# Forward pass of conditioned feed-forward, mLSTM, HGRN, gated-linear and differential-attention layers

A Trainium2 kernel in Tile, and a series of changes to it. Each change is traced through the code, then its result is given.

The kernel keeps 512 tokens of width 1024 on chip and runs feed-forward layers, a mixer of mLSTM and HGRN heads, a gated linear attention layer and a differential attention layer in sequence. Projection weights arrive by DMA and are split into high and low parts, and the tensor engine forms each product with them from three matmuls that accumulate in PSUM. One PSUM tile `PS` covers all eight banks; `ps(role)` hands out banks in turn from the table that `banks` selected. The scalar and vector engines move results from PSUM into fixed SBUF buffers such as `ym`, or into the rotating `tmp` tiles. Tracked reads and writes of tiles order the engines in code order, and `chained` and `act` add edges for accumulation order and activation tables.

## The inputs

The reference program's inputs, by name, type and shape:

~~~text
x: float32 [1, 512, 1024]
c: float32 [1, 1024]
ada_w: float32 [1, 1024, 9216]
ada_b: float32 [1, 9216]
ffn1_pre_g: float32 [1, 1024]
ffn1_post_g: float32 [1, 1024]
ffn1_w_gate: float32 [1, 1024, 2816]
ffn1_w_up: float32 [1, 1024, 2816]
ffn1_w_down: float32 [1, 2816, 1024]
mix_pre_g: float32 [1, 1024]
mix_post_g: float32 [1, 1024]
w_in: float32 [1, 1024, 4104]
mlstm_conv_w: float32 [1, 4, 1024]
mlstm_conv_b: float32 [1, 1024]
mlstm_gate_b: float32 [1, 8]
mlstm_norm_g: float32 [1, 512]
hgrn_lb_logits: float32 [2, 512]
hgrn_norm_g: float32 [1, 512]
w_out: float32 [1, 1024, 1024]
ffn2_pre_g: float32 [1, 1024]
ffn2_post_g: float32 [1, 1024]
ffn2_w_gate: float32 [1, 1024, 2816]
ffn2_w_up: float32 [1, 1024, 2816]
ffn2_w_down: float32 [1, 2816, 1024]
c_2: float32 [1, 1024]
positions_2: int32 [1, 512]
ada_w_2: float32 [2, 1024, 6144]
ada_b_2: float32 [2, 6144]
norm_g_2: float32 [2, 2, 1024]
mlp_w1_2: float32 [2, 1024, 4096]
mlp_w2_2: float32 [2, 4096, 1024]
gla_w_in_2: float32 [1, 1024, 3088]
gla_w_a2_2: float32 [1, 16, 512]
gla_b_a_2: float32 [1, 512]
gla_b_r_2: float32 [1, 1024]
gla_norm_g_2: float32 [1, 256]
gla_w_o_2: float32 [1, 1024, 1024]
diff_w_in_2: float32 [1, 1024, 3072]
diff_lambda_2: float32 [1, 4, 64]
diff_subln_g_2: float32 [1, 128]
diff_w_o_2: float32 [1, 1024, 1024]
final_g_2: float32 [1024]
~~~

## The kernel

This version passes the check below. Parts that the changes do not touch are left out, as marked.

~~~python
import math
from contextlib import ExitStack
import concourse.bass as bass
import concourse.bass_isa as bass_isa
import concourse.tile as tile
from concourse import mybir
from concourse._compat import with_exitstack
from concourse.masks import make_identity
F32 = mybir.dt.float32
F32R = mybir.dt.float32r
I32 = mybir.dt.int32
U8 = mybir.dt.uint8
BF16 = mybir.dt.bfloat16
AF = mybir.ActivationFunctionType
ALU = mybir.AluOpType
AX = mybir.AxisListType
T = 512
D = 1024
KD = 8
EPS = 1e-6
NEG = -1e30
FULL = (0, T)
HALVES = ((0, 256), (256, 256))
NW = 6
NRAW = 2
NTMP = 6
NSM = 28
BG = {"ffn": 8.0, "mix": 16.0}
@with_exitstack
def kernel_body(ctx: ExitStack, tc: tile.TileContext, a: dict, out: bass.AP):
    nc = tc.nc
    V, S, G, PE = nc.vector, nc.scalar, nc.gpsimd, nc.tensor
    const = ctx.enter_context(tc.tile_pool(name="const", bufs=1))
    wp = ctx.enter_context(tc.tile_pool(name="wp", bufs=NW))
    rawp = ctx.enter_context(tc.tile_pool(name="rawp", bufs=NRAW))
    tp = ctx.enter_context(tc.tile_pool(name="tp", bufs=1))
    pp = ctx.enter_context(tc.tile_pool(name="pp", bufs=1, space=bass.MemoryType.PSUM))
    FFN_BANKS = {"pj": (0, 1, 2, 3, 4, 5), "pt": (6, 7)}
    MIX_BANKS = {"pj": (0, 1, 2), "pt": (3, 4), "po": (5,), "pd": (6,), "hp": (5, 6), "pc": (7,)}
    DIFF_BANKS = {"pj": (0, 1), "tr": (2,), "po": (3,), "sc": (4, 6)}
    DIFF_IN_BANKS = {"pj": (0, 1, 2, 3)}
    OUT_BANKS = {"pj": (0, 1, 2, 3), "pt": (4, 5, 6, 7)}
    roles = [FFN_BANKS]
    turn = {}
    def banks(r):
        roles[0] = r
    PS = pp.tile([128, 8 * 512], F32, tag="PS", name="PS")
    def ps(role="pt", n=1):
        bs = roles[0][role]
        i = turn.get(bs, 0)
        turn[bs] = i + 1
        b = bs[i % len(bs)]
        return PS[:, b * 512:b * 512 + n * 512]
    fixed = {}
    def sl(tag, dt=F32, w=512):
        if tag in fixed:
            t = fixed[tag][dt == F32R]
            return (t if dt in (F32, F32R) else t.bitcast(dt))[:, 0:w]
        return tp.tile([128, w], dt, tag=tag, name=tag, bufs=1)
    def tl(dt=F32, w=512):
        return tp.tile([128, w], dt, tag="tmp", name="tmp", bufs=NTMP)
    def sm(w, tag="sm", bufs=NSM):
        return tp.tile([128, w], F32, tag=tag, name=tag, bufs=bufs)
    def ct(shape, name, dt=F32):
        return const.tile(shape, dt, tag=name, name=name)
# ... lines 66 to 70 left out
    def chained():
        last = []
        def f(ins):
            if last:
                tc.add_manual_dep(ins.ins, last[-1].ins.name,
                                  mybir.DependencyInfo(mybir.DependencyClass.NoSync, mybir.DependencyReason.DATA),
                                  reason="psum accumulation order")
            last.append(ins)
        return f
    TABLES = {AF.Exp: "natural_log_exp_and_others", AF.Ln: "natural_log_exp_and_others", AF.Silu: "silu_and_others",
              AF.Sin: "silu_and_others", AF.Sigmoid: "sigmoid_and_others"}
    table = [None, None, []]
    def after(ins, first):
        tc.add_manual_dep(ins.ins, first.ins.name,
                          mybir.DependencyInfo(mybir.DependencyClass.NoSync, mybir.DependencyReason.DATA),
                          reason="activation table")
    def act(out, in_, func, **kw):
        name = TABLES.get(func)
        if name and name != table[0]:
            load = S.preload_act_table_set(name)
            for ins in table[2]:
                after(load, ins)
            table[:] = name, load, []
        ins = S.activation(out, in_, func, **kw)
        if name:
            after(ins, table[1])
            table[2].append(ins)
        return ins
    def region(name, w):
        o = -(-nc._sbuf_addr_for_side("left") // 32) * 32
        nc.alloc_sbuf_tensor(name, [128, w], F32)
        made = {}
        def at(c0, n, dt):
            t = f"{name}{'f' if dt == F32 else 'r'}{c0}_{n}"
            if t not in made:
                made[t] = nc.alloc_sbuf_tensor_at(t, [128, n], dt, offset=o + 4 * c0).ap()
            return made[t]
        return at
    XB = region("XB", 16 * 512 + 32)
    o_ = 0
    for i in range(16):
        w_ = 520 if 4 <= i < 8 else 512
        fixed[f"xb{i}"] = XB(o_, w_, F32), XB(o_, w_, F32R)
        o_ += w_
    XA = region("XA", 16 * 512)
# ... lines 116 to 118 left out
    Y = const.tile([128, 8 * 512], F32, tag="Y", name="Y")
    for i in range(4):
        fixed[f"y{i}"] = Y[:, i * 1024:i * 1024 + 1024], None
    RS = const.tile([128, 4 * 512], F32, tag="RS", name="RS")
# ... lines 123 to 155 left out
    ]]
    def flat(ap):
        r = len(ap.shape)
        names = "abcd"[: r - 1]
# ... lines 160 to 173 left out
    h = const.tile([128, 4, D], F32, tag="h", name="h")
# ... lines 175 to 178 left out
    def ada_steps(w, c0, sc, bias, name, post=None, f=1.0):
        st = {}
        def step(half, kk):
            if kk == 0:
                st["acc"] = tp.tile([128, 512], F32, tag="acc", name="acc", bufs=1)
            acc = st["acc"]
            c = c0 + half * 512
            raw = rawp.tile([128, 2, 512], F32, tag="araw", name="araw", bufs=2)
# ... lines 187 to 201 left out
            if row:
                hs = slice(half * 512, half * 512 + 512)
                rt = rawp.tile([128, 2, 512], F32, tag="araw", name="araw", bufs=2)
# ... lines 205 to 229 left out
    def phase(steps, pace):
        assert not jobs
        jobs.extend(steps)
        clk[1] = clk[0]
        clk[2] = pace
    def mod(name):
        while name not in mods:
            bg()
        return mods[name]
    def col1(j):
        b = cols["ada_b1"][:, j * 8:j * 8 + 8] if j < 2 else cols["ada_b2"][:, (j - 2) * 8:(j - 1) * 8]
        return ada_steps(a["ada_w"][0], j * 1024, silu_c, b, f"mod{j}")
    def row1(j, post, f):
        return ada_steps(a["ada_w"][0], j * 1024, silu_c, a["ada_b"][0, j * 1024:(j + 1) * 1024], f"mod{j}", post, f)
    def col2(l, j):
        b = cols["ada_b_2"][:, (l * 6 + j) * 8:(l * 6 + j + 1) * 8]
        return ada_steps(a["ada_w_2"][l], j * 1024, silu_c2, b, f"mod{l}_{j}")
    def row2(l, j):
        return ada_steps(a["ada_w_2"][l], j * 1024, silu_c2, a["ada_b_2"][l, j * 1024:(j + 1) * 1024], f"mod{l}_{j}")
    def scale_col(sc, g, name):
        r = ct([128, KD], name)
        V.scalar_tensor_tensor(r, sc, 1.0, g, op0=ALU.add, op1=ALU.mult)
        return r
# ... lines 253 to 255 left out
    def group(w, k0, kn, c0, cn, uc=128):
        raw = rawp.tile([128, kn, cn], F32, tag="raw", name="raw")
        nc.sync.dma_start(raw, w[k0 * 128:(k0 + kn) * 128, c0:c0 + cn].rearrange("(k p) c -> p k c", p=128))
        units = []
        for u in range(cn // uc):
            wt = wp.tile([128, 2, kn, uc], F32R, tag="w", name="w")
            parts2(wt, raw[:, :, u * uc:(u + 1) * uc])
            units.append(wt)
        return units
    def group_k(w, k0, kn, c0, cn, uk):
        units = []
        step = 2048 // cn
        for r0 in range(0, kn, step):
            n = min(step, kn - r0)
            raw = rawp.tile([128, n, cn], F32, tag="raw", name="raw")
            nc.sync.dma_start(raw, w[(k0 + r0) * 128:(k0 + r0 + n) * 128, c0:c0 + cn]
                              .rearrange("(k p) c -> p k c", p=128))
            for u in range(0, n, uk):
                m = min(uk, n - u)
                wt = wp.tile([128, 2, m, cn], F32R, tag="w", name="w")
# ... lines 276 to 288 left out
    def tm(p, wts, X, blk):
        s = blk * 128
        n = 0
        last = sum(wt.shape[2] for wt in wts) - 1
        work(0.65 * (last + 1) * wts[0].shape[3] / 512)
        for wt in wts:
            for k in range(wt.shape[2]):
                xh, xl = X[n]
                PE.matmul(p, lhsT=xh[:, s:s + 128], rhs=wt[:, 0, k, :], start=n == 0, stop=False)
                PE.matmul(p, lhsT=xh[:, s:s + 128], rhs=wt[:, 1, k, :], start=False, stop=False)
                PE.matmul(p, lhsT=xl[:, s:s + 128], rhs=wt[:, 0, k, :], start=False, stop=n == last)
                n += 1
    def pair(bank, i):
        return sl(f"{bank}{2 * i}", F32R), sl(f"{bank}{2 * i + 1}", F32R)
    def new_X(bank):
        return [pair(bank, k) for k in range(KD)]
    def new_y():
        return [sl(f"y{b}", w=D) for b in range(4)]
    def powr(ms, w=1):
        r = sm(8)[:, 0:w]
        G.tensor_tensor(r, ms, mhalf[:, 0:w], op=ALU.pow)
        return r
    def rstd(ssum, n, w=1):
        ms = sm(8)[:, 0:w]
        V.tensor_scalar(ms, ssum, 1.0 / n, EPS, op0=ALU.mult, op1=ALU.add)
        return powr(ms, w)
    C2 = (slice(0, 512), slice(512, 1024))
    class Sums:
        def __init__(self, j):
            self.t, self.j, self.n = sm(8).rearrange("p (c b) -> p c b", b=4), j, 0
# ... lines 319 to 331 left out
    def halves(t):
        return t.rearrange("p (a b) -> p a b", a=2)
    def to_X(X, y, A, sh, half, role="pt"):
        for kp in range(4):
            p = ps(role)
# ... lines 337 to 356 left out
        def __init__(self, row, X, A, sh):
            self.row, self.X, self.A, self.sh = row, X, A, sh
# ... lines 359 to 378 left out
        def __init__(self, row, X, A, sh):
            self.row, self.X, self.A, self.sh = row, X, A, sh
# ... lines 381 to 401 left out
    def second_half(w, k0, X, y1, y, end):
        wts = [group_k(w, k0, len(X), c * 512, 512, 2) for c in range(2)]
        for half in range(2):
            for c in (1, 0):
                for blk in (2 * half, 2 * half + 1):
                    p = ps("pj")
                    tm(p, wts[c], X, blk)
                    if end.early is None:
                        t = y[blk][:, C2[c]]
                        V.tensor_tensor(halves(t), y1[blk][c], halves(p), op=ALU.add)
                        p = t
                    end.part(y, blk, c, p)
            end.done(y, half)
    def ffn(X, w1, w2, wd, parts, bank, end, wgs=None):
        first = wgs is not None
        wgs = wgs or {}
        def hidden(f, span, hx):
            s, n = span
            i, c = divmod(f, 2)
            if w2 is not None and i == 1:
                i, c = -f, 0
            if i not in wgs:
                c0, n_ = (f * 128, 128) if i < 0 else (i * 256, 256)
                wgs[i] = (group(w1, 0, KD, c0, n_), group(w2, 0, KD, c0, n_) if w2 is not None else None)
            g1, g2 = wgs[i]
            p1 = ps("pj")
            fm(p1[:, 0:n], g1[c], X, span)
            t = tl()
            if w2 is not None:
                p2 = ps("pj")
                fm(p2[:, 0:n], g2[c], X, span)
                act(t[:, 0:n], p1[:, 0:n], AF.Silu)
                V.tensor_tensor(t[:, 0:n], t[:, 0:n], p2[:, 0:n], op=ALU.mult)
                act(hx[0][:, s:s + n], t[:, 0:n], AF.Copy)
            else:
                act(t[:, 0:n], p1[:, 0:n], AF.Relu)
                act(hx[0][:, s:s + n], t[:, 0:n], AF.Square)
                V.tensor_tensor(t[:, 0:n], t[:, 0:n], t[:, 0:n], op=ALU.mult)
            V.tensor_tensor(hx[1][:, s:s + n], t[:, 0:n], hx[0][:, s:s + n].bitcast(F32), op=ALU.subtract)
        f0 = 0
        y = new_y()
        ahead = 0
        for pi, P in enumerate(parts):
            hx = [pair(bank, (f0 + i) % 8) for i in range(P)]
            nsplit = ahead
            if pi == 0 and not first:
                nsplit = 3 if w2 is not None else 6
                for span in HALVES:
                    for ff in range(nsplit):
                        hidden(ff, span, hx[ff])
            for ff in range(nsplit, P):
                hidden(f0 + ff, FULL, hx[ff])
            ahead = min(2, 8 - P)
            if pi < len(parts) - 1:
                for i in range(ahead):
                    hidden(f0 + P + i, FULL, pair(bank, (f0 + P + i) % 8))
            if pi < len(parts) - 1:
                for c in range(2):
                    wts = group_k(wd, f0, P, c * 512, 512, 2)
                    for blk in range(4):
                        p = ps("pj")
                        tm(p, wts, hx, blk)
                        if pi == 0:
                            act(y[blk][:, C2[c]], p, AF.Copy)
                        else:
                            V.tensor_tensor(y[blk][:, C2[c]], y[blk][:, C2[c]], p, op=ALU.add)
                        if pi == len(parts) - 2 and end.early is not None:
                            end.early(blk, c, y[blk][:, C2[c]])
            else:
                second_half(wd, f0, hx, [[halves(t[:, cs]) for cs in C2] for t in y], y, end)
            f0 += P
    def tm_full(w, X, c0, sink):
        wt = group_k(w, 0, KD, c0, 512, 2)
        for blk in range(4):
            p = ps("pj")
            tm(p, wt, X, blk)
            sink(blk, p)
    def ffn1_group(c0, n):
        return [group(a[w][0], 0, KD, c0, n) for w in ("ffn1_w_gate", "ffn1_w_up")]
    aw = a["ada_w"][0].rearrange("(k p) c -> p k c", p=128)
    sh1, A1, b1 = ct([128, KD], "sh1"), ct([128, KD], "Am1"), ct([128, KD], "b1")
    V.tensor_scalar(b1, cols["ada_b1"][:, 8:16], 1.0, None, op0=ALU.add)
    acc2 = tp.tile([128, 512], F32, tag="acc", name="acc", bufs=1)
    def start_raw(m):
        raw = XB(m % 4 * 2048, 2048, F32).rearrange("p (k c) -> p k c", c=256)
        for j in range(2):
            nc.sync.dma_start(raw[:, :, j * 128:(j + 1) * 128], aw[:, :, (1 - j) * 1024 + m * 128:(1 - j) * 1024 + m * 128 + 128])
        return raw
    def start_x(m, raw):
# ... lines 491 to 495 left out
        for j in range(2):
            PE.matmul(p[:, j:j + 1], lhsT=acc[:, j * 128:(j + 1) * 128], rhs=one_c, start=True, stop=True)
        ms = slice(m, m + 1)
        V.scalar_tensor_tensor(A1[:, ms], p[:, 0:1], b1[:, ms], cols["ffn1_pre_g"][:, ms], op0=ALU.add, op1=ALU.mult)
        V.tensor_tensor(sh1[:, ms], p[:, 1:2], cols["ada_b1"][:, ms], op=ALU.add)
# ... lines 501 to 503 left out
        v = sp("v")
        act(v, p, AF.Identity, scale=A1[:, ms], bias=sh1[:, ms])
        act(X[m][0], v, AF.Copy)
        V.tensor_tensor(X[m][1], v, X[m][0].bitcast(F32), op=ALU.subtract)
    raws = []
    for blk in range(4):
        nc.sync.dma_start(h[:, blk, :], a["x"][0, blk * 128:(blk + 1) * 128, :])
    X = new_X("xa")
# ... lines 512 to 530 left out
    for i, items in enumerate(rows):
        load_cols(items, nc.sync, f"cols{i + 1}")
    merge_g = ct([128, 8], "merge_g")
    V.tensor_copy(merge_g[:, 0:4], cols["merge_g"])
    V.tensor_copy(merge_g[:, 4:8], cols["hnorm_g"])
    silu_c2 = ct([128, 8], "silu_c2")
    act(silu_c2, cols["c_2"], AF.Silu)
    ng = cols["norm_g_2"]
    def lz(f):
        got = []
        def g():
            if not got:
                got.append(f())
            return got[0]
        return g
    def scaled(name, g, out_name):
        return lz(lambda: scale_col(mod(name), g, out_name))
    def moded(name):
        return lambda: mod(name)
    phase(row1(2, a["ffn1_post_g"][0], 0.5) + col1(4) + col1(3) + col1(7) + col1(6), BG["ffn"])
    Xm = new_X("xa")
    ffn(X, a["ffn1_w_gate"][0], a["ffn1_w_up"][0], a["ffn1_w_down"][0], (6,8,8), "xb",
        PostEnd(moded("mod2"), Xm, scaled("mod4", cols["mix_pre_g"], "A2"), moded("mod3")), wgs1)
    phase(row1(5, a["mix_post_g"][0], 1.0), BG["mix"])
    banks(MIX_BANKS)
    lmask = {}
    for b in (1, 2, 4, 8, 16, 32, 64):
        nb = 64 // b
        m = tl()[:, 0:128].rearrange("p (a e b) -> p a e b", e=2, b=b)
        G.memset(m, 0.0)
        G.memset(m[:, :, 1, :], 1.0)
        G.affine_select(out=m, in_=m, pattern=[[-2 * b, nb], [0, 2], [0, b]], compare_op=ALU.is_ge, fill=0.0,
                        base=0, channel_multiplier=1)
# ... lines 564 to 569 left out
        elif b == 16:
            top = mf
        else:
            V.tensor_tensor(top, top, mf, op=ALU.add)
    lmask[16] = ct([128, 128], "lm16", U8)
# ... lines 575 to 603 left out
    def proj2(c0, X, w):
        wt = group(w, 0, KD, c0, 256)
        r = []
        for c in range(2):
            p = ps("pj")
            fm(p, wt[c], X, FULL)
            r.append(p)
        return r
    def fm_split(w, X, c0s, sink):
        wts = [group(w, 0, KD, c0, 256) for c0 in c0s]
        for span in HALVES:
            for u, wt in enumerate(wts):
                for c in range(2):
                    p = ps("pj")
                    fm(p[:, 0:256], wt[c], X, span)
                    sink(u, c, span, p[:, 0:256])
    def head_X(X, k, gain):
        p = ps("pj")
        for c in range(4):
            PE.transpose(p[:, c * 128:(c + 1) * 128], ym[c][:, k * 128:(k + 1) * 128], ident)
        act(X[0], p, AF.Copy, scale=gain)
        V.scalar_tensor_tensor(X[1], p, gain, X[0].bitcast(F32), op0=ALU.mult, op1=ALU.subtract)
    def kept():
        v = XA(0, 2048, F32).rearrange("p (n t) -> p n t", t=512)
        return [(v[:, 2 * (b % 2):2 * (b % 2) + 2, b // 2 * 256:b // 2 * 256 + 256], halves(ym[b][:, C2[1]]))
                for b in range(4)]
    def first_half(w, k0, c, X, y1, early=None):
        wts = group_k(w, k0, 4, c * 512, 512, 2)
        for blk in range(4):
            p = ps("pj")
            tm(p, wts, X, blk)
            if early is not None:
                early(blk, c, p)
            else:
                act(y1[blk][c], halves(p), AF.Copy)
    def gate_into(cs, fn, bias=None):
        def sink(blk, p):
            if bias is not None:
                V.tensor_tensor(ym[blk][:, cs], p, bias[:, cs], op=ALU.add)
            else:
                act(ym[blk][:, cs], p, AF.Copy)
        return sink
    def gates_on(cs, fn):
        for blk in range(4):
            act(ym[blk][:, cs], ym[blk][:, cs], fn)
    def c4(t):
        return t.rearrange("p (c l) -> p c l", l=128)
    def chunk_scan(dst, src, np_=128):
        for c in range(4):
            cs = slice(c * 128, (c + 1) * 128)
            V.tensor_tensor_scan(dst[0:np_, cs], ones[0:np_, :], src[0:np_, cs], 0.0, op0=ALU.mult, op1=ALU.add)
    def transpose4(src):
        pt = ps()
        for c in range(4):
            PE.transpose(pt[:, c * 128:(c + 1) * 128], src[:, c * 128:(c + 1) * 128], ident)
        return pt
    ym = new_y()
    def head_sums(srcs):
        ss = sm(8)[:, 0:4]
        for c in range(4):
            junk = tl(BF16, w=D)
            act(junk[:, 0:srcs[c].shape[1]], srcs[c], AF.Square, accum_out=ss[:, c:c + 1])
        return ss
    def norm_into(srcs, r, c0):
        n = srcs[0].shape[1]
        for c in range(4):
            g = ym[c][:, c0:c0 + n]
            V.scalar_tensor_tensor(g, srcs[c], r[:, c:c + 1], g, op0=ALU.mult, op1=ALU.mult)
    def hgrn_head(hd):
        f, q, k, qe = (sl(f"xb{i + hd % 2}") for i in (12, 8, 10, 14))
        bc = f
        A = Abuf[hd % 2]
        ket = tl()
        dec = sm(8)
        st = {}
        def put(L, R, mask, big=()):
            p = ps()
            for c in range(4):
                PE.matmul(p[:, c * 128:(c + 1) * 128], lhsT=L[:, c * 128:(c + 1) * 128],
                          rhs=R[:, c * 128:(c + 1) * 128], start=True, stop=True)
            for b, X_ in big:
                for n in range(256 // b):
                    o, r_ = n * 2 * b, n * 2 * b % 128
                    PE.matmul(p[r_:r_ + b, o + b:o + 2 * b], lhsT=X_[:, o:o + b], rhs=X_[:, o + b:o + 2 * b],
                              start=True, stop=True)
            V.copy_predicated(c4(A), mask.unsqueeze(1).to_broadcast([128, 4, 128]), c4(p))
        def level(b):
            X_ = tl()
            def v4(t):
                return t.rearrange("p (n e b) -> p n e b", e=2, b=b)
            if b == 64:
                for c in range(4):
                    mid = c4(bc)[:, c, 63:64]
                    o = c * 128
                    act(X_[:, o:o + 64], bc[:, o:o + 64], AF.Exp, scale=-1.0, bias=mid)
                    V.tensor_scalar(X_[:, o + 64:o + 128], bc[:, o + 64:o + 128], mid, None, op0=ALU.subtract)
                act(v4(X_)[:, :, 1, :], v4(X_)[:, :, 1, :], AF.Exp)
            else:
                nb = 256 // b
                mid = v4(bc)[:, :, 0, b - 1:b].to_broadcast([128, nb, b])
# ... lines 704 to 709 left out
        def scores():
            V.tensor_scalar(f, f, oml[:, hd:hd + 1], lb[:, hd:hd + 1], op0=ALU.mult, op1=ALU.add)
            act(k, f, AF.Copy, scale=-1.0, bias=1.0)
            act(f, f, AF.Ln)
            chunk_scan(bc, f)
            put(k, q, idm)
            for b in (1, 2, 4, 8):
                X_ = level(b)
                put(X_, X_, lmask[b])
            X_ = level(16)
            put(X_, X_, lmask[16], [(b, level(b)) for b in (32, 64)])
            act(qe, bc, AF.Exp)
            V.tensor_copy(dec[:, 0:4], c4(qe)[:, :, 127])
            V.tensor_tensor(qe, q, qe, op=ALU.mult)
            ke = tl()
            for c in range(4):
                cs = slice(c * 128, (c + 1) * 128)
                act(ke[:, cs], bc[:, cs], AF.Exp, scale=-1.0, bias=c4(bc)[:, c, 127:128])
            V.tensor_tensor(ke, ke, k, op=ALU.mult)
            act(ket, transpose4(ke), AF.Copy)
        def values():
            po = ps("hp")
            St = None
            ch = chained()
            for c in range(4):
                cs = slice(c * 128, (c + 1) * 128)
                vc = hv[c][:, hd * 128:(hd + 1) * 128]
                ch(PE.matmul(po[:, cs], lhsT=A[:, cs], rhs=vc, start=True, stop=c == 0))
                if c > 0:
                    ch(PE.matmul(po[:, cs], lhsT=qe[:, cs], rhs=St, start=False, stop=True))
                if c < 3:
                    pst = ps("pc")
                    PE.matmul(pst[:, 0:128], lhsT=ket[:, cs], rhs=vc, start=True, stop=True)
                    Sn = sm(256, "st", 2)[:, 0:128]
                    if c == 0:
                        V.tensor_copy(Sn, pst[:, 0:128])
                    else:
                        V.scalar_tensor_tensor(Sn, St, dec[:, c:c + 1], pst[:, 0:128], op0=ALU.mult, op1=ALU.add)
                    St = Sn
            srcs = st["po"] = [po[:, c * 128:(c + 1) * 128] for c in range(4)]
            st["r"] = rstd(head_sums(srcs), 128, 4)
        def norm():
            norm_into(st["po"], st["r"], 512 + hd * 128)
        return scores, values, norm
    def f_sink(hp):
        def sink(u, c, span, p):
            s, n = span
            act(sl(f"xb{(12, 8)[u] + c}")[:, s:s + n], p, (AF.Sigmoid, AF.Silu)[u])
        return sink
    def hv_sink(blk, p):
        act(hv[blk], p, AF.Copy)
    def mv_sink(blk, p):
        act(mv[blk].rearrange("p (h c) -> p h c", c=130)[:, :, 0:128], c4(p), AF.Copy)
    fm_split(win, Xm, (2568, 2056), f_sink(0))
    hs = [hgrn_head(hd) for hd in range(2)]
    hs[0][0]()
    tm_full(win, Xm, 3080, hv_sink)
    tm_full(win, Xm, 3592, gate_into(slice(512, 1024), AF.Silu))
    hs[0][1]()
    hs[1][0]()
    hs[1][1]()
    for u, c0 in enumerate((2568 + 256, 2056 + 256)):
        for i, p in enumerate(proj2(c0, Xm, win)):
            f_sink(1)(u, i, FULL, p)
    gates_on(slice(512, 1024), AF.Silu)
    hs[0][2]()
    hs[1][2]()
    hs = [hgrn_head(hd) for hd in (2, 3)]
    hs[0][0]()
    tm_full(win, Xm, 1024, mv_sink)
    tm_full(win, Xm, 1536, gate_into(slice(0, 512), AF.Sigmoid))
    hs[0][1]()
    hs[0][2]()
    hs[1][0]()
    hs[1][1]()
    hs[1][2]()
    gates_on(slice(0, 512), AF.Sigmoid)
    gb = ct([128, 2], "gb")
    nc.sync.dma_start(gb[0:4, :], a["mlstm_gate_b"].rearrange("o (t h) -> h (o t)", t=2))
    wt = group(win, 0, KD, 2048, 128)
    pg = ps("pj")
    fm(pg, wt[0], Xm, FULL)
    graw = tl()
    V.tensor_copy(graw[0:8, :], pg[0:8, :])
    pf = ps()
    PE.matmul(pf[0:4, :], lhsT=ident[0:8, 4:8], rhs=graw[0:8, :], start=True, stop=True)
    li = graw
    V.tensor_scalar(li[0:4, :], graw[0:4, :], gb[0:4, 0:1], None, op0=ALU.add)
    lg = sl("rowI")
    act(lg[0:4, :], pf[0:4, :], AF.Abs, bias=gb[0:4, 1:2])
    act(lg[0:4, :], lg[0:4, :], AF.Exp, scale=-1.0)
    act(lg[0:4, :], lg[0:4, :], AF.Ln, bias=1.0)
    lf = sl("rowR")
    V.tensor_scalar(lf[0:4, :], pf[0:4, :], gb[0:4, 1:2], 0.0, op0=ALU.add, op1=ALU.min)
    V.tensor_tensor(lf[0:4, :], lf[0:4, :], lg[0:4, :], op=ALU.subtract)
    bcm = tl()
    chunk_scan(bcm, lf, 4)
    mt = tl()
    V.tensor_tensor_scan(mt[0:4, :], lf[0:4, :], li[0:4, :], NEG, op0=ALU.add, op1=ALU.max)
    R = lf
# ... lines 810 to 834 left out
    def mlstm_head(hd, q, k):
        V.tensor_scalar(k, k, 128.0 ** -0.5, None, op0=ALU.mult)
        pR = ps()
        PE.matmul(pR, lhsT=ident[0:4, hd:hd + 1].to_broadcast([4, 128]), rhs=R[0:4, :], start=True, stop=True)
        W = sl(f"xb{12 + hd % 2}")
        V.tensor_tensor(c4(W), c4(pR), cneg.unsqueeze(1).to_broadcast([128, 4, 128]), op=ALU.add)
        for c in range(4):
            act(W[:, c * 128:(c + 1) * 128], W[:, c * 128:(c + 1) * 128], AF.Exp,
                         bias=gcol[:, c * 4 + hd:c * 4 + hd + 1])
        pA = ps()
        PE.matmul(pA, lhsT=ident[0:4, hd:hd + 1].to_broadcast([4, 128]), rhs=it[0:4, :], start=True, stop=True)
        qa = sl(f"xb{14 + hd % 2}")
        act(qa, pA, AF.Exp)
        dc = sm(8)
        V.tensor_copy(dc[:, 0:4], c4(qa)[:, :, 127])
        V.tensor_copy(dc[:, 4:8], c4(W)[:, :, 127])
        V.tensor_tensor(qa, q, qa, op=ALU.mult)
        pk = transpose4(k)
        kt = tl()
        for c in range(4):
            act(kt[:, c * 128:(c + 1) * 128], pk[:, c * 128:(c + 1) * 128], AF.Copy, scale=dc[:, 4 + c:5 + c])
        pS = ps()
        for c in range(4):
            cs = slice(c * 128, (c + 1) * 128)
            PE.matmul(pS[:, cs], lhsT=k[:, cs], rhs=q[:, cs], start=True, stop=True)
        st = W
        V.tensor_tensor(st, W, pS, op=ALU.mult)
        po2 = [ps("po"), ps("pd")]
        po = [po2[c // 2][:, (c % 2) * 130:(c % 2) * 130 + 130] for c in range(4)]
        C = None
        ch = [chained(), chained()]
        for c in range(4):
            cs = slice(c * 128, (c + 1) * 128)
            va = mv[c].rearrange("p (h c) -> p h c", c=130)[:, hd, :]
            ch[c // 2](PE.matmul(po[c], lhsT=st[:, cs], rhs=va, start=True, stop=c == 0))
            if c > 0:
                ch[c // 2](PE.matmul(po[c], lhsT=qa[:, cs], rhs=C, start=False, stop=True))
            if c < 3:
                pc = ps("pc")
                PE.matmul(pc[:, 0:130], lhsT=kt[:, cs], rhs=va, start=True, stop=True)
                Cn = sm(256, "st", 2)[:, 0:130]
                if c == 0:
                    V.tensor_copy(Cn, pc[:, 0:130])
                else:
                    V.scalar_tensor_tensor(Cn, C, dc[:, c:c + 1], pc[:, 0:130], op0=ALU.mult, op1=ALU.add)
                C = Cn
        srcs = [p[:, 0:128] for p in po]
        ss = head_sums(srcs)
        dn = sm(16, "dn", 2)
        for c in range(4):
            act(dn[:, c:c + 1], po[c][:, 128:129], AF.Abs)
        V.tensor_tensor(dn[:, 0:4], dn[:, 0:4], gcol[:, 16:32].rearrange("p (c h) -> p c h", h=4)[:, :, hd], op=ALU.max)
        V.reciprocal(dn[:, 4:8], dn[:, 0:4])
        V.tensor_tensor(dn[:, 8:12], dn[:, 4:8], dn[:, 4:8], op=ALU.mult)
        V.tensor_tensor(dn[:, 8:12], dn[:, 8:12], ss, op=ALU.mult)
        r = rstd(dn[:, 8:12], 128, 4)
        V.tensor_tensor(dn[:, 12:16], r, dn[:, 4:8], op=ALU.mult)
        norm_into(srcs, dn[:, 12:16], hd * 128)
    qk = []
    for hp, (qs, ks) in enumerate(((8, 10), (0, 2))):
        qq = [conv(p, hp * 2 + i, f"xb{qs + i}") for i, p in enumerate(proj2(hp * 256, Xm, win))]
        kk = [conv(p, 4 + hp * 2 + i, f"xb{ks + i}") for i, p in enumerate(proj2(512 + hp * 256, Xm, win))]
        qk += list(zip(qq, kk))
    mlstm_head(0, *qk[0])
    mlstm_head(1, *qk[1])
    Xo = [pair("xb", k) for k in (4, 5, 0, 1)] + [pair("xa", k) for k in range(4, 8)]
    for k in range(4, 8):
        head_X(Xo[k], k, merge_g[:, k:k + 1])
    y1 = kept()
    first_half(a["w_out"][0], 4, 0, Xo[4:8], y1)
    mlstm_head(2, *qk[2])
    first_half(a["w_out"][0], 4, 1, Xo[4:8], y1)
    mlstm_head(3, *qk[3])
    for k in range(4):
        head_X(Xo[k], k, merge_g[:, k:k + 1])
    X2 = new_X("xa")
    banks(FFN_BANKS)
    second_half(a["w_out"][0], 0, Xo[0:4], y1, ym,
                PostEnd(moded("mod5"), X2, scaled("mod7", cols["ffn2_pre_g"], "A3"), moded("mod6")))
    banks(FFN_BANKS)
    phase(row1(8, a["ffn2_post_g"][0], 0.5) + col2(0, 1) + col2(0, 0) + col2(0, 4) + col2(0, 3), BG["ffn"])
    X3 = new_X("xa")
    ffn(X2, a["ffn2_w_gate"][0], a["ffn2_w_up"][0], a["ffn2_w_down"][0], (6,8,8), "xb",
        PostEnd(moded("mod8"), X3, scaled("mod0_1", ng[:, 0:8], "At0"), moded("mod0_0")))
    phase(row2(0, 2), BG["mix"])
    banks(MIX_BANKS)
    Abuf = []
    for i in range(2):
        Abuf.append(sl(f"A{i}"))
        G.memset(Abuf[i], 0.0)
    gmask = tl()[:, 0:128].rearrange("p (a b) -> p a b", b=64)
    G.memset(gmask, 1.0)
    G.affine_select(out=gmask, in_=gmask, pattern=[[64, 2], [1, 64]], compare_op=ALU.is_ge, fill=0.0, base=0,
                    channel_multiplier=-1)
# ... lines 929 to 931 left out
    V.memset(wa2, 0.0)
    nc.sync.dma_start(wa2[112:128, :], a["gla_w_a2_2"][0])
    gw = a["gla_w_in_2"][0]
    gv = [[sl(f"xb{2 * i + j}") for j in range(2)] for i in range(4)]
    def g_sink(j):
        def sink(blk, p):
            act(gv[blk][j], p, AF.Copy)
        return sink
    def qk_sink(u, c, span, p):
        s, n = span
        act(sl(f"xb{(8, 10)[u] + c}")[:, s:s + n], p, AF.Copy, scale=(128.0 ** -0.5, 1.0)[u])
    fm_split(gw, X3, (0, 512), qk_sink)
    wt = group(gw, 0, KD, 2960, 128)
    pa = ps("pj")
    fm(pa, wt[0], X3, FULL)
    alr = sl("rowR")
    act(alr, pa, AF.Copy)
    ym = new_y()
    def e64(t):
        return t.rearrange("p (c e l) -> p c e l", e=2, l=64)
    def gla_head(hd):
        q, k, bc, qe = (sl(f"xb{i + hd % 2}") for i in (8, 10, 12, 14))
        A = Abuf[hd % 2]
# ... lines 955 to 957 left out
        def gates():
# ... lines 959 to 961 left out
            L = tl()
# ... lines 963 to 970 left out
            V.tensor_copy(dec[:, 0:4], c4(qe)[:, :, 127])
        def scores():
            V.tensor_tensor(qe, qe, q, op=ALU.mult)
            ke = tl()
# ... lines 975 to 997 left out
            V.copy_predicated(c4(A), gm8.unsqueeze(1).to_broadcast([128, 4, 128]), c4(p))
        def values():
            po2 = [ps("po"), ps("pd")]
            po = st["po"] = [po2[c // 2][:, (c % 2) * 256:(c % 2) * 256 + 256] for c in range(4)]
            St, ket = None, st["ket"]
            ch = [chained(), chained()]
            for c in range(4):
                cs = slice(c * 128, (c + 1) * 128)
                vc = gv[c][hd // 2][:, (hd % 2) * 256:(hd % 2) * 256 + 256]
                ch[c // 2](PE.matmul(po[c], lhsT=A[:, cs], rhs=vc, start=True, stop=c == 0))
                if c > 0:
                    ch[c // 2](PE.matmul(po[c], lhsT=qe[:, cs], rhs=St, start=False, stop=True))
                if c < 3:
                    pst = ps("pc")
                    PE.matmul(pst[:, 0:256], lhsT=ket[:, cs], rhs=vc, start=True, stop=True)
                    Sn = sm(256, "st", 2)
                    if c == 0:
                        V.tensor_copy(Sn, pst[:, 0:256])
                    else:
                        V.scalar_tensor_tensor(Sn, St, dec[:, c:c + 1], pst[:, 0:256], op0=ALU.mult, op1=ALU.add)
                    St = Sn
            st["r"] = rstd(head_sums(po), 256, 4)
        def norm():
            norm_into(st["po"], st["r"], hd * 256)
        return gates, scores, values, norm
    nba = ct([128, 4], "nba")
    V.tensor_scalar(nba, cols["b_a"], -1.0 / 16.0, None, op0=ALU.mult)
    brow = sl("brow", w=D)
    nc.sync.dma_start(brow, a["gla_b_r_2"][0].partition_broadcast(128))
    gain = [cols["gla_g"][:, k % 2:k % 2 + 1] for k in range(KD)]
    hs = [gla_head(hd) for hd in range(4)]
    hs[0][0]()
    hs[1][0]()
    hs[0][1]()
    tm_full(gw, X3, 1024, g_sink(0))
    hs[0][2]()
    hs[1][1]()
    tm_full(gw, X3, 2048, gate_into(slice(0, 512), AF.Silu, brow))
    gates_on(slice(0, 512), AF.Silu)
    hs[0][3]()
    hs[1][2]()
    hs[2][0]()
    for u, c0 in enumerate((256, 512 + 256)):
        for i, p in enumerate(proj2(c0, X3, gw)):
            qk_sink(u, i, FULL, p)
    hs[1][3]()
    hs[3][0]()
    hs[2][1]()
    tm_full(gw, X3, 1536, g_sink(1))
    hs[2][2]()
    hs[3][1]()
    tm_full(gw, X3, 2560, gate_into(slice(512, 1024), AF.Silu, brow))
    gates_on(slice(512, 1024), AF.Silu)
    hs[2][3]()
    hs[3][2]()
    Xo = [pair("xa", k) for k in range(4, 8)] + [pair("xb", k) for k in range(4, 8)]
    for k in range(4):
        head_X(Xo[k], k, gain[k])
    wo = a["gla_w_o_2"][0]
    X4 = new_X("xa")
    end4 = GateEnd(moded("mod0_2"), X4, scaled("mod0_4", ng[:, 8:16], "Ac0"), moded("mod0_3"))
    first_half(wo, 0, 0, Xo[0:4], None, end4.early)
    hs[3][3]()
    first_half(wo, 0, 1, Xo[0:4], None, end4.early)
    for k in range(4, 8):
        head_X(Xo[k], k, gain[k])
    banks(FFN_BANKS)
    second_half(wo, 4, Xo[4:8], None, ym, end4)
    banks(FFN_BANKS)
    phase(row2(0, 5) + col2(1, 1) + col2(1, 0) + col2(1, 4) + col2(1, 3), BG["ffn"])
    X5 = new_X("xa")
    ffn(X4, a["mlp_w1_2"][0], None, a["mlp_w2_2"][0], (6,8,6,6,6), "xb",
        GateEnd(moded("mod0_5"), X5, scaled("mod1_1", ng[:, 16:24], "At1"), moded("mod1_0")))
    phase(row2(1, 2), BG["mix"])
    banks(DIFF_BANKS)
    lambda_init = 0.8 - 0.6 * math.exp(-0.3 * 1)
    posi = ct([128, 4], "posi", I32)
    nc.sync.dma_start(posi, a["positions_2"].rearrange("o (b p) -> p (o b)", p=128))
    posf = ct([128, 4], "posf")
    V.tensor_copy(posf, posi)
    invf = ct([128, 8], "invf")
    for j in range(8):
        V.memset(invf[:, j:j + 1], FREQS[j])
# ... lines 1081 to 1089 left out
    PI_ = 3.1415925
# ... lines 1091 to 1096 left out
    cosT = ct([128, 4, 8], "cosT")
    act(cosT, ang, AF.Sin, scale=-1.0, bias=hpi)
    lamr = tl()[:, 0:256]
    nc.sync.dma_start(lamr, a["diff_lambda_2"][0].rearrange("a b -> (a b)").partition_broadcast(128))
    lamv = lamr.rearrange("p (a b) -> p a b", b=64)
# ... lines 1102 to 1129 left out
    def heads4(t):
        return t.rearrange("p (n l) -> p n l", l=512)
    QT = heads4(Y)
    KT = [heads4(XB(8 * 512 + 32 + g * 2048, 2048, F32)) for g in range(2)]
    vts = [[sl(f"xb{g * 4 + b}") for b in range(4)] for g in range(2)]
    def diff_head(hd):
# ... lines 1136 to 1141 left out
        def scores(i):
            L = (i + 1) * 128
# ... lines 1144 to 1164 left out
            act(aT[i], pt[:, 0:L], AF.Copy)
        def values():
            po = ps("po")
            ch = chained()
            for i in range(4):
                for j in range(i + 1):
                    ch(PE.matmul(po[:, i * 128:(i + 1) * 128], lhsT=aT[i][:, j * 128:(j + 1) * 128],
                                 rhs=vt[j][:, hl * 128:(hl + 1) * 128], start=j == 0, stop=j == i))
            return po
        def norm(po):
            ss = head_sums([po[:, c * 128:(c + 1) * 128] for c in range(4)])
            V.reciprocal(r1, s1)
            V.tensor_tensor(r2, r1, r1, op=ALU.mult)
            V.tensor_tensor(r2, r2, ss, op=ALU.mult)
            r = rstd(r2, 128, 4)
            V.tensor_tensor(cc, r, r1, op=ALU.mult)
            for c in range(4):
                act(c4(q)[:, c, :], c4(po)[:, c, :], AF.Copy, scale=cc[:, c:c + 1])
        return scores, values, norm
    Xo = [pair("xa", i) for i in range(4)] + [(sl(f"xb{8 + i}", F32R), sl(f"xb{i}", F32R)) for i in range(4)]
    def diff_X(hd):
        X = Xo[hd]
# ... lines 1187 to 1208 left out
    def run_heads(hds, between, after):
        late = []
        for n, hd in enumerate(hds):
            scores, values, norm = diff_head(hd)
            for i in range(4):
                scores(i)
                if i == 0 and late:
                    late[0](), late.pop(0)
                if 1 <= i <= 2 and late:
                    late[0](), late.pop(0)
                if between:
                    between.pop(0)()
            st = {}
            late = [lambda v=values, st=st: st.update(po=v()), lambda f=norm, st=st: f(st["po"]), lambda hd=hd: after(hd)]
        for f in late:
            f()
        for f in between:
            f()
# ... lines 1227 to 1234 left out
    def first_out(c):
        wts = group_k(wo, 0, 4, c * 512, 512, 2)
        def f(blk):
            p = ps("pj")
            tm(p, wts, Xo[0:4], blk)
            end6.early(blk, c, p)
        return f
    fo = []
    def fill(n):
        if n % 8 == 0:
            fo.append(first_out(n // 8))
        if n % 2 == 0:
            fo[n // 8]((n % 8) // 2)
    run_heads(range(4, 8), [lambda n=n: fill(n) for n in range(16)],
              diff_X)
    banks(FFN_BANKS)
    yb = XB(2048, 2048, F32)
    y = [Y[:, 2048:3072], Y[:, 3072:4096], yb[:, 0:1024], yb[:, 1024:2048]]
    second_half(wo, 4, Xo[4:8], None, y, end6)
    banks(FFN_BANKS)
    phase(row2(1, 5), BG["ffn"])
    frow = sl("brow", w=D)
    nc.sync.dma_start(frow, a["final_g_2"].partition_broadcast(128))
    ffn(X6, a["mlp_w1_2"][1], None, a["mlp_w2_2"][1], (6,8,6,6,6), "xb",
        LastEnd(moded("mod1_5"), frow, None, None))
def _consts():
    import numpy as np
    fr = [float(np.float32(500000.0) ** np.float32(-np.float32(2 * j) / np.float32(16))) for j in range(8)]
    c1 = 6.28125
    r = 2 * math.pi - c1
    c2 = float(np.frombuffer(np.uint32(np.frombuffer(np.float32(r).tobytes(), np.uint32)[0] & 0xFFFFF000).tobytes(),
                             np.float32)[0])
    c3 = float(np.float32(r - c2))
    return fr, (c1, c2, c3)
FREQS, TWO_PI = _consts()
_INS = [
    "x", "c", "ada_w", "ada_b", "ffn1_pre_g", "ffn1_post_g", "ffn1_w_gate", "ffn1_w_up", "ffn1_w_down", "mix_pre_g",
    "mix_post_g", "w_in", "mlstm_conv_w", "mlstm_conv_b", "mlstm_gate_b", "mlstm_norm_g", "hgrn_lb_logits",
    "hgrn_norm_g", "w_out", "ffn2_pre_g", "ffn2_post_g", "ffn2_w_gate", "ffn2_w_up", "ffn2_w_down", "c_2",
    "positions_2", "ada_w_2", "ada_b_2", "norm_g_2", "mlp_w1_2", "mlp_w2_2", "gla_w_in_2", "gla_w_a2_2",
    "gla_b_a_2", "gla_b_r_2", "gla_norm_g_2", "gla_w_o_2", "diff_w_in_2", "diff_lambda_2", "diff_subln_g_2",
    "diff_w_o_2", "final_g_2",
]
def kernel(**inputs):
    import numpy as _np
    import concourse.bacc as _bacc
    import concourse.tile as _tile
    from concourse import mybir as _mybir
    from concourse.bass_utils import run_bass_kernel_spmd as _run
    nc = _bacc.Bacc("TRN2", target_bir_lowering=False, num_devices=1)
    arrays, args = {}, {}
    for name in _INS:
        v = _np.ascontiguousarray(inputs[name])
        arrays[f"in_{name}_dram"] = v
        args[name] = nc.dram_tensor(f"in_{name}_dram", v.shape, _mybir.dt.from_np(v.dtype), kind="ExternalInput").ap()
    o = nc.dram_tensor("out_0_dram", (1, T, D), F32, kind="ExternalOutput").ap()
    with _tile.TileContext(nc) as tc:
        kernel_body(tc, args, o)
    r = _run(nc, [arrays], core_ids=[0])
    return r.results[0]["out_0_dram"]
~~~

## The check

Each version is built for the chip and then run in the instruction-level simulator with its race detector on. The run must end, and the outputs must be finite and agree with the reference within bounds. A version can fail by a data race (a PSUM bank conflict among them), a semaphore race, a deadlock, NaN or inf, wrong values, a read of memory that it has not written, or a refusal by the build. The simulator fills memory that was never written with NaN and refuses most reads of bytes that still belong to an earlier tile. Tile gives a tile its slot at its first write; tiles of one tag take their slots in the order in which the code first writes them, while other ready work may be reordered; a deadlock over slots is found when the kernel is built.

## Change 1, to the kernel above

This one passes the check and is taken as given; a later change starts from it.

~~~diff
--- before.py
+++ after.py
@@ -27,7 +27,7 @@
 NSM = 28
 BG = {"ffn": 8.0, "mix": 16.0}
 @with_exitstack
-def kernel_body(ctx: ExitStack, tc: tile.TileContext, a: dict, out: bass.AP):
+def kernel_body(ctx: ExitStack, tc: tile.TileContext, a: dict, out: bass.AP, dbg=None):
     nc = tc.nc
     V, S, G, PE = nc.vector, nc.scalar, nc.gpsimd, nc.tensor
     const = ctx.enter_context(tc.tile_pool(name="const", bufs=1))
~~~

## Change 2, on top of change 1

This one passes the check and is taken as given; later changes start from it.

~~~diff
--- before.py
+++ after.py
@@ -96,6 +96,9 @@
             after(ins, table[1])
             table[2].append(ins)
         return ins
+    def dump(name, ap):
+        if dbg and name in dbg:
+            nc.sync.dma_start(dbg[name], ap)
     def region(name, w):
         o = -(-nc._sbuf_addr_for_side("left") // 32) * 32
         nc.alloc_sbuf_tensor(name, [128, w], F32)
@@ -476,6 +479,7 @@
             p = ps("pj")
             tm(p, wt, X, blk)
             sink(blk, p)
+    PHASE(nc, "start")
     def ffn1_group(c0, n):
         return [group(a[w][0], 0, KD, c0, n) for w in ("ffn1_w_gate", "ffn1_w_up")]
     aw = a["ada_w"][0].rearrange("(k p) c -> p k c", p=128)
@@ -547,10 +551,13 @@
         return lz(lambda: scale_col(mod(name), g, out_name))
     def moded(name):
         return lambda: mod(name)
+    PHASE(nc, "block 1: feed-forward 1")
     phase(row1(2, a["ffn1_post_g"][0], 0.5) + col1(4) + col1(3) + col1(7) + col1(6), BG["ffn"])
     Xm = new_X("xa")
     ffn(X, a["ffn1_w_gate"][0], a["ffn1_w_up"][0], a["ffn1_w_down"][0], (6,8,8), "xb",
         PostEnd(moded("mod2"), Xm, scaled("mod4", cols["mix_pre_g"], "A2"), moded("mod3")), wgs1)
+    dump("h1", h)
+    PHASE(nc, "block 1: mixer")
     phase(row1(5, a["mix_post_g"][0], 1.0), BG["mix"])
     banks(MIX_BANKS)
     lmask = {}
@@ -784,6 +791,7 @@
     hs[1][1]()
     hs[1][2]()
     gates_on(slice(0, 512), AF.Sigmoid)
+    PHASE(nc, 'mlstm')
     gb = ct([128, 2], "gb")
     nc.sync.dma_start(gb[0:4, :], a["mlstm_gate_b"].rearrange("o (t h) -> h (o t)", t=2))
     wt = group(win, 0, KD, 2048, 128)
@@ -916,6 +924,8 @@
     X3 = new_X("xa")
     ffn(X2, a["ffn2_w_gate"][0], a["ffn2_w_up"][0], a["ffn2_w_down"][0], (6,8,8), "xb",
         PostEnd(moded("mod8"), X3, scaled("mod0_1", ng[:, 0:8], "At0"), moded("mod0_0")))
+    dump("h3", h)
+    PHASE(nc, "block 2, layer 0: gated linear attention")
     phase(row2(0, 2), BG["mix"])
     banks(MIX_BANKS)
     Abuf = []
@@ -1049,6 +1059,7 @@
     tm_full(gw, X3, 2560, gate_into(slice(512, 1024), AF.Silu, brow))
     gates_on(slice(512, 1024), AF.Silu)
     hs[2][3]()
+    PHASE(nc, "glao")
     hs[3][2]()
     Xo = [pair("xa", k) for k in range(4, 8)] + [pair("xb", k) for k in range(4, 8)]
     for k in range(4):
@@ -1063,11 +1074,15 @@
         head_X(Xo[k], k, gain[k])
     banks(FFN_BANKS)
     second_half(wo, 4, Xo[4:8], None, ym, end4)
+    dump("h4", h)
+    PHASE(nc, "block 2, layer 0: MLP")
     banks(FFN_BANKS)
     phase(row2(0, 5) + col2(1, 1) + col2(1, 0) + col2(1, 4) + col2(1, 3), BG["ffn"])
     X5 = new_X("xa")
     ffn(X4, a["mlp_w1_2"][0], None, a["mlp_w2_2"][0], (6,8,6,6,6), "xb",
         GateEnd(moded("mod0_5"), X5, scaled("mod1_1", ng[:, 16:24], "At1"), moded("mod1_0")))
+    dump("h5", h)
+    PHASE(nc, "block 2, layer 1: differential attention")
     phase(row2(1, 2), BG["mix"])
     banks(DIFF_BANKS)
     lambda_init = 0.8 - 0.6 * math.exp(-0.3 * 1)
@@ -1247,10 +1262,13 @@
             fo[n // 8]((n % 8) // 2)
     run_heads(range(4, 8), [lambda n=n: fill(n) for n in range(16)],
               diff_X)
+    PHASE(nc, "diffo")
     banks(FFN_BANKS)
     yb = XB(2048, 2048, F32)
     y = [Y[:, 2048:3072], Y[:, 3072:4096], yb[:, 0:1024], yb[:, 1024:2048]]
     second_half(wo, 4, Xo[4:8], None, y, end6)
+    dump("h6", h)
+    PHASE(nc, "block 2, layer 1: MLP and the last normalisation")
     banks(FFN_BANKS)
     phase(row2(1, 5), BG["ffn"])
     frow = sl("brow", w=D)
@@ -1267,6 +1285,8 @@
     c3 = float(np.float32(r - c2))
     return fr, (c1, c2, c3)
 FREQS, TWO_PI = _consts()
+def PHASE(nc, name):
+    pass
 _INS = [
     "x", "c", "ada_w", "ada_b", "ffn1_pre_g", "ffn1_post_g", "ffn1_w_gate", "ffn1_w_up", "ffn1_w_down", "mix_pre_g",
     "mix_post_g", "w_in", "mlstm_conv_w", "mlstm_conv_b", "mlstm_gate_b", "mlstm_norm_g", "hgrn_lb_logits",
~~~

## Change 3, on top of change 2

~~~diff
--- before.py
+++ after.py
@@ -36,7 +36,7 @@
     tp = ctx.enter_context(tc.tile_pool(name="tp", bufs=1))
     pp = ctx.enter_context(tc.tile_pool(name="pp", bufs=1, space=bass.MemoryType.PSUM))
     FFN_BANKS = {"pj": (0, 1, 2, 3, 4, 5), "pt": (6, 7)}
-    MIX_BANKS = {"pj": (0, 1, 2), "pt": (3, 4), "po": (5,), "pd": (6,), "hp": (5, 6), "pc": (7,)}
+    MIX_BANKS = {"pj": (0, 1, 2), "pt": (3, 4), "po": (5,), "pd": (6,), "pc": (7,)}
     DIFF_BANKS = {"pj": (0, 1), "tr": (2,), "po": (3,), "sc": (4, 6)}
     DIFF_IN_BANKS = {"pj": (0, 1, 2, 3)}
     OUT_BANKS = {"pj": (0, 1, 2, 3), "pt": (4, 5, 6, 7)}
@@ -735,7 +735,7 @@
             V.tensor_tensor(ke, ke, k, op=ALU.mult)
             act(ket, transpose4(ke), AF.Copy)
         def values():
-            po = ps("hp")
+            po = ps("po")
             St = None
             ch = chained()
             for c in range(4):
@@ -905,6 +905,7 @@
         qk += list(zip(qq, kk))
     mlstm_head(0, *qk[0])
     mlstm_head(1, *qk[1])
+    PHASE(nc, "mixo")
     Xo = [pair("xb", k) for k in (4, 5, 0, 1)] + [pair("xa", k) for k in range(4, 8)]
     for k in range(4, 8):
         head_X(Xo[k], k, merge_g[:, k:k + 1])
@@ -919,6 +920,8 @@
     banks(FFN_BANKS)
     second_half(a["w_out"][0], 0, Xo[0:4], y1, ym,
                 PostEnd(moded("mod5"), X2, scaled("mod7", cols["ffn2_pre_g"], "A3"), moded("mod6")))
+    dump("h2", h)
+    PHASE(nc, "block 1: feed-forward 2")
     banks(FFN_BANKS)
     phase(row1(8, a["ffn2_post_g"][0], 0.5) + col2(0, 1) + col2(0, 0) + col2(0, 4) + col2(0, 3), BG["ffn"])
     X3 = new_X("xa")
~~~

The change removes the `hp` role from `MIX_BANKS`, makes `values` in `hgrn_head` take its bank from `po`, and adds two `PHASE` calls and a `dump`. Two things are to be checked: whether each head's `st["po"]` still holds that head's sums when its `norm` reads them, and whether every role requested through `ps` under `MIX_BANKS` still has an entry.

`values` stores in `st["po"]` four 128-column slices of the bank that `ps` returned, which are views and no copy. With `"po": (5,)`, `i % len(bs)` is 0 at every request, so heads 0 and 1 both receive bank 5, `PS[:, 2560:3072]`. The calls run `hs[0][1]()`, `hs[1][0]()`, `hs[1][1]()`, and only later `hs[0][2]()` and `hs[1][2]()`. Head 1's matmuls into `po[:, cs]` with `start=True` cover all 512 columns, and the Trainium skill's PSUM page says that such a first matmul overwrites.

`PS` is one tile, so code order is what gets enforced: head 0's sums are written, squared, overwritten by head 1, then read by head 0's `norm`. That call multiplies head 1's sums by head 0's `st["r"]` and gate into `ym[c][:, 512:640]`. `head_X` with `k` equal to 4 carries those columns into the output projection.

The roles do resolve: `values` asks for `po`, and `pj`, `pt`, `po`, `pd` and `pc` keep entries. The program builds and ends, with head 0's mixer columns wrong.

Verdict: it gives wrong values.

Result: the version gave wrong values.

~~~text
output 0 (1, 512, 1024): relative error 3.811e-01 (under 2e-2 is asked for); farthest at (0, 57, 192): -2.142686128616333 for 1.970381259918213
~~~

## Change 4, on top of change 2

~~~diff
--- before.py
+++ after.py
@@ -36,7 +36,7 @@
     tp = ctx.enter_context(tc.tile_pool(name="tp", bufs=1))
     pp = ctx.enter_context(tc.tile_pool(name="pp", bufs=1, space=bass.MemoryType.PSUM))
     FFN_BANKS = {"pj": (0, 1, 2, 3, 4, 5), "pt": (6, 7)}
-    MIX_BANKS = {"pj": (0, 1, 2), "pt": (3, 4), "po": (5,), "pd": (6,), "hp": (5, 6), "pc": (7,)}
+    MIX_BANKS = {"pj": (0, 1, 2), "pt": (3, 4), "po": (5,), "pd": (6,), "pc": (7,)}
     DIFF_BANKS = {"pj": (0, 1), "tr": (2,), "po": (3,), "sc": (4, 6)}
     DIFF_IN_BANKS = {"pj": (0, 1, 2, 3)}
     OUT_BANKS = {"pj": (0, 1, 2, 3), "pt": (4, 5, 6, 7)}
@@ -479,7 +479,6 @@
             p = ps("pj")
             tm(p, wt, X, blk)
             sink(blk, p)
-    PHASE(nc, "start")
     def ffn1_group(c0, n):
         return [group(a[w][0], 0, KD, c0, n) for w in ("ffn1_w_gate", "ffn1_w_up")]
     aw = a["ada_w"][0].rearrange("(k p) c -> p k c", p=128)
@@ -551,7 +550,6 @@
         return lz(lambda: scale_col(mod(name), g, out_name))
     def moded(name):
         return lambda: mod(name)
-    PHASE(nc, "block 1: feed-forward 1")
     phase(row1(2, a["ffn1_post_g"][0], 0.5) + col1(4) + col1(3) + col1(7) + col1(6), BG["ffn"])
     Xm = new_X("xa")
     ffn(X, a["ffn1_w_gate"][0], a["ffn1_w_up"][0], a["ffn1_w_down"][0], (6,8,8), "xb",
@@ -735,7 +733,7 @@
             V.tensor_tensor(ke, ke, k, op=ALU.mult)
             act(ket, transpose4(ke), AF.Copy)
         def values():
-            po = ps("hp")
+            po = ps("po")
             St = None
             ch = chained()
             for c in range(4):
@@ -905,6 +903,7 @@
         qk += list(zip(qq, kk))
     mlstm_head(0, *qk[0])
     mlstm_head(1, *qk[1])
+    PHASE(nc, "mixo")
     Xo = [pair("xb", k) for k in (4, 5, 0, 1)] + [pair("xa", k) for k in range(4, 8)]
     for k in range(4, 8):
         head_X(Xo[k], k, merge_g[:, k:k + 1])
@@ -924,8 +923,6 @@
     X3 = new_X("xa")
     ffn(X2, a["ffn2_w_gate"][0], a["ffn2_w_up"][0], a["ffn2_w_down"][0], (6,8,8), "xb",
         PostEnd(moded("mod8"), X3, scaled("mod0_1", ng[:, 0:8], "At0"), moded("mod0_0")))
-    dump("h3", h)
-    PHASE(nc, "block 2, layer 0: gated linear attention")
     phase(row2(0, 2), BG["mix"])
     banks(MIX_BANKS)
     Abuf = []
@@ -1081,8 +1078,6 @@
     X5 = new_X("xa")
     ffn(X4, a["mlp_w1_2"][0], None, a["mlp_w2_2"][0], (6,8,6,6,6), "xb",
         GateEnd(moded("mod0_5"), X5, scaled("mod1_1", ng[:, 16:24], "At1"), moded("mod1_0")))
-    dump("h5", h)
-    PHASE(nc, "block 2, layer 1: differential attention")
     phase(row2(1, 2), BG["mix"])
     banks(DIFF_BANKS)
     lambda_init = 0.8 - 0.6 * math.exp(-0.3 * 1)
@@ -1262,7 +1257,6 @@
             fo[n // 8]((n % 8) // 2)
     run_heads(range(4, 8), [lambda n=n: fill(n) for n in range(16)],
               diff_X)
-    PHASE(nc, "diffo")
     banks(FFN_BANKS)
     yb = XB(2048, 2048, F32)
     y = [Y[:, 2048:3072], Y[:, 3072:4096], yb[:, 0:1024], yb[:, 1024:2048]]
~~~

The change removes the `hp` role from `MIX_BANKS`, has `values` in `hgrn_head` use `po`, and removes or adds several `PHASE` and `dump` calls. Two things are to be checked: whether the edited `PHASE` and `dump` calls have no effect on the built program when `dbg` is `None`, and whether bank 5 keeps one head's `st["po"]` intact until that head's `norm` has read it.

The body of `PHASE` is `pass`, and `dump` issues its DMA only under `if dbg and name in dbg`. `kernel` calls `kernel_body(tc, args, o)`, so `dbg` is `None` and the test stops at its first term. Adding or deleting these calls changes no instruction.

Bank 5 is the whole of `"po": (5,)`, and the `values` of every HGRN head takes it. `st["po"]` holds four slices of `PS[:, 2560:3072]`, not copies. `hs[0][1]()` fills the bank with head 0's sums and derives `st["r"]` from them. `hs[1][1]()` then writes the same 512 columns for head 1, each 128-column group opening with `start=True`. Head 0's `norm`, `hs[0][2]()`, stands after that, behind `gates_on(slice(512, 1024), AF.Silu)`.

Since all accesses go through the one tile `PS`, the tracked order is exactly this. Head 0's `norm_into` reads head 1's sums, scales them by head 0's `r`, and stores the product in `ym[c][:, 512:640]`. Heads 2 and 3 call `norm` before the next `values`, so the damage is head 0's columns, and it reaches the output.

Verdict: it gives wrong values.

Result: the version gave wrong values.

~~~text
output 0 (1, 512, 1024): relative error 3.811e-01 (under 2e-2 is asked for); farthest at (0, 57, 192): -2.142686128616333 for 1.9703868627548218
~~~

## Change 5, on top of change 2

~~~diff
--- before.py
+++ after.py
@@ -36,7 +36,7 @@
     tp = ctx.enter_context(tc.tile_pool(name="tp", bufs=1))
     pp = ctx.enter_context(tc.tile_pool(name="pp", bufs=1, space=bass.MemoryType.PSUM))
     FFN_BANKS = {"pj": (0, 1, 2, 3, 4, 5), "pt": (6, 7)}
-    MIX_BANKS = {"pj": (0, 1, 2), "pt": (3, 4), "po": (5,), "pd": (6,), "hp": (5, 6), "pc": (7,)}
+    MIX_BANKS = {"pj": (0, 1, 2), "pt": (3, 4), "po": (5,), "pd": (6,), "pc": (7,)}
     DIFF_BANKS = {"pj": (0, 1), "tr": (2,), "po": (3,), "sc": (4, 6)}
     DIFF_IN_BANKS = {"pj": (0, 1, 2, 3)}
     OUT_BANKS = {"pj": (0, 1, 2, 3), "pt": (4, 5, 6, 7)}
@@ -646,13 +646,11 @@
     def gate_into(cs, fn, bias=None):
         def sink(blk, p):
             if bias is not None:
-                V.tensor_tensor(ym[blk][:, cs], p, bias[:, cs], op=ALU.add)
-            else:
-                act(ym[blk][:, cs], p, AF.Copy)
+                t = tl()
+                V.tensor_tensor(t, p, bias[:, cs], op=ALU.add)
+                p = t
+            act(ym[blk][:, cs], p, fn)
         return sink
-    def gates_on(cs, fn):
-        for blk in range(4):
-            act(ym[blk][:, cs], ym[blk][:, cs], fn)
     def c4(t):
         return t.rearrange("p (c l) -> p c l", l=128)
     def chunk_scan(dst, src, np_=128):
@@ -682,7 +680,6 @@
         A = Abuf[hd % 2]
         ket = tl()
         dec = sm(8)
-        st = {}
         def put(L, R, mask, big=()):
             p = ps()
             for c in range(4):
@@ -735,7 +732,7 @@
             V.tensor_tensor(ke, ke, k, op=ALU.mult)
             act(ket, transpose4(ke), AF.Copy)
         def values():
-            po = ps("hp")
+            po = ps("po")
             St = None
             ch = chained()
             for c in range(4):
@@ -753,11 +750,9 @@
                     else:
                         V.scalar_tensor_tensor(Sn, St, dec[:, c:c + 1], pst[:, 0:128], op0=ALU.mult, op1=ALU.add)
                     St = Sn
-            srcs = st["po"] = [po[:, c * 128:(c + 1) * 128] for c in range(4)]
-            st["r"] = rstd(head_sums(srcs), 128, 4)
-        def norm():
-            norm_into(st["po"], st["r"], 512 + hd * 128)
-        return scores, values, norm
+            srcs = [po[:, c * 128:(c + 1) * 128] for c in range(4)]
+            norm_into(srcs, rstd(head_sums(srcs), 128, 4), 512 + hd * 128)
+        return scores, values
     def f_sink(hp):
         def sink(u, c, span, p):
             s, n = span
@@ -778,19 +773,13 @@
     for u, c0 in enumerate((2568 + 256, 2056 + 256)):
         for i, p in enumerate(proj2(c0, Xm, win)):
             f_sink(1)(u, i, FULL, p)
-    gates_on(slice(512, 1024), AF.Silu)
-    hs[0][2]()
-    hs[1][2]()
     hs = [hgrn_head(hd) for hd in (2, 3)]
     hs[0][0]()
     tm_full(win, Xm, 1024, mv_sink)
     tm_full(win, Xm, 1536, gate_into(slice(0, 512), AF.Sigmoid))
     hs[0][1]()
-    hs[0][2]()
     hs[1][0]()
     hs[1][1]()
-    hs[1][2]()
-    gates_on(slice(0, 512), AF.Sigmoid)
     PHASE(nc, 'mlstm')
     gb = ct([128, 2], "gb")
     nc.sync.dma_start(gb[0:4, :], a["mlstm_gate_b"].rearrange("o (t h) -> h (o t)", t=2))
@@ -1043,7 +1032,6 @@
     hs[0][2]()
     hs[1][1]()
     tm_full(gw, X3, 2048, gate_into(slice(0, 512), AF.Silu, brow))
-    gates_on(slice(0, 512), AF.Silu)
     hs[0][3]()
     hs[1][2]()
     hs[2][0]()
@@ -1057,7 +1045,6 @@
     hs[2][2]()
     hs[3][1]()
     tm_full(gw, X3, 2560, gate_into(slice(512, 1024), AF.Silu, brow))
-    gates_on(slice(512, 1024), AF.Silu)
     hs[2][3]()
     PHASE(nc, "glao")
     hs[3][2]()
~~~

The change moves the gate activation into `gate_into`, deletes `gates_on`, and merges the `hgrn_head` `norm` step into `values`, which now uses the `po` role in place of `hp`. Two things are to be checked: whether each head's reads of bank 5 finish before the next head's matmuls overwrite it, and whether the gates in `ym` are activated exactly once before `norm_into` multiplies by them.

Under `MIX_BANKS` each HGRN head's `ps("po")` is bank 5. `values` now ends in `norm_into(srcs, rstd(head_sums(srcs), 128, 4), 512 + hd * 128)`, so both sets of readers, the `AF.Square` activations and the `V.scalar_tensor_tensor` calls, are issued inside the call that filled the bank. The next matmuls into bank 5 come from the next head's `values`, and after head 3 from `mlstm_head`. All are views of the single tile `PS`, so the overwrite is a tracked write after read and waits for them. `hgrn_head` returns two functions, and the four calls of index 2 on its heads are deleted. Head 0's sums are used up before head 1 writes.

Four `gate_into` calls remain: columns 512 to 1023 and 0 to 511 in each of the two layers. Each applies `fn` in its one `act` into `ym`, and all four `gates_on` calls are gone with the function. Each gate call precedes the `norm_into` of its columns: `hs[0][1]()` and `mlstm_head` in the mixer, `hs[0][3]()` and `hs[2][3]()` first in the gated layer. Each gate is activated once. With `brow`, each `t` is written by one add and last read by the `act` behind it, so its `tmp` slot comes free without a later tile.

Verdict: it passes the check.

Result: the version passed the check.
